# Two transformer layers: delta-rule mixer with routed experts, then modulated attention

A Trainium2 kernel in Tile, and a series of changes to it. Each change is traced through the code, then its result is given.

Stage a builds the first layer's mixer output and adds it to `x`. Stage c routes 256 tokens to 32 experts, handles tokens beyond 32 per expert in a loop under `tc.If(nov > 0)`, and runs the experts four at a time in eight units `u`. Stage d is the second layer, with attention over latent and context tokens and a feed-forward part. Weights stream through `load_block` into 8 KiB slots, eight under the tag `blk` and, for part of the expert weights in stage c, four under `rx`. Tile orders the engines from the tiles that each instruction reads and writes, and a new tile waits until a slot of its tag has been released by all its readers and writers.

## The inputs

The reference program's inputs, by name, type and shape:

~~~text
x: float32 [1, 256, 1024]
attn_norm: float32 [1, 1024]
w_in: float32 [1, 1024, 3592]
conv_w: float32 [1, 4, 1536]
A_log: float32 [1, 4]
dt_bias: float32 [1, 4]
gdn_norm: float32 [1, 128]
w_out: float32 [1, 1024, 1024]
ffn_norm: float32 [1, 1024]
w_group: float32 [1, 1024, 4]
w_router: float32 [1, 1024, 32]
w_gate: float32 [1, 4, 8, 1024, 256]
w_up: float32 [1, 4, 8, 1024, 256]
w_down: float32 [1, 4, 8, 256, 1024]
final_norm: float32 [1024]
c_2: float32 [1, 1024]
ctx_2: float32 [1, 256, 1024]
c_ctx_2: float32 [1024]
w_mod_2: float32 [1, 1024, 6144]
b_mod_2: float32 [1, 6144]
norm1_g_2: float32 [1, 1024]
w_in_2: float32 [1, 1024, 2304]
qn_a_2: float32 [1, 64]
kn_a_2: float32 [1, 64]
sink_a_2: float32 [1, 8]
qn_b_2: float32 [1, 64]
kn_b_2: float32 [1, 64]
rpb_b_2: float32 [1, 8, 15, 31]
on_a_2: float32 [1, 512]
on_b_2: float32 [1, 512]
w_out_2: float32 [1, 1024, 1024]
norm2_g_2: float32 [1, 1024]
w_gate_2: float32 [1, 1024, 2816]
w_up_2: float32 [1, 1024, 2816]
w_down_2: float32 [1, 2816, 1024]
~~~

## The kernel

This version passes the check below. Parts that the changes do not touch are left out, as marked.

~~~python
from contextlib import ExitStack
import numpy as np
import concourse.bass as bass
import concourse.tile as tile
from concourse import mybir
from concourse._compat import with_exitstack
F32 = mybir.dt.float32
F32R = mybir.dt.float32r
BF16 = mybir.dt.bfloat16
AF = mybir.ActivationFunctionType
ALU = mybir.AluOpType
AX = mybir.AxisListType
PSUM = bass.MemoryType.PSUM
P = 128
D = 1024
EPS = 1e-6
NEG = -1.0e30
C_ID, C_TRI = 0, 128
C_IO = 256
C_DN = C_IO + 32
C_SP = C_DN + 8
C_BM = C_SP + 1
C_SL = C_BM + 4
C_ROPE = C_SL + 2
C_CM = C_ROPE + 256
C_J = C_CM + 64
C_W = C_J + P
def constants():
# ... lines 29 to 53 left out
    for n in range(7):
        b = 1 << n
        same = (i[:, None] // (2 * b)) == (i[None, :] // (2 * b))
        m = same & ((i[:, None] // b) % 2 == 1) & ((i[None, :] // b) % 2 == 0)
        l[:, n] = m if n else m.T
    e = i[:32, None, None] == 4 * np.arange(8)[None, :, None] + (i // 32)[None, None, :]
    return {"cst": c, "lvl": l.reshape(P, -1), "cst2": e.reshape(32, -1).astype(np.float32)}
@with_exitstack
def tile_kernel(ctx: ExitStack, tc: tile.TileContext, I, out, dbg=None):
    nc = tc.nc
    PE, ACT, DVE, POOL, SP = nc.tensor, nc.scalar, nc.vector, nc.gpsimd, nc.sync
    const = ctx.enter_context(tc.tile_pool(name="const", bufs=1))
    ring = ctx.enter_context(tc.tile_pool(name="ring", bufs=NRING))
    pers = ctx.enter_context(tc.tile_pool(name="pers", bufs=1))
    pso = ctx.enter_context(tc.tile_pool(name="pso", bufs=1, space=PSUM))
    S_ = {}
    def open_stage(name, psum):
        st = ExitStack()
        S_["act"] = st.enter_context(tc.tile_pool(name="act_" + name, bufs=1, reuse_waits="tile"))
        if psum:
            S_["ps"] = st.enter_context(tc.tile_pool(name="ps_" + name, bufs=1, space=PSUM, reuse_waits="tile"))
        S_["banks"] = psum
        S_["tmp"] = S_["act"]
        S_["junk"] = {"a": ("g2", G2), "c": ("jk", 2), "d": ("prb2", 3)}[name]
        return st
    def at(shape, tag, name, bufs=1, dt=F32):
        return S_["act"].tile(shape, dt, tag=tag, name=name, bufs=bufs)
    def open_part(name, psum):
        st = ExitStack()
        S_["tmp"] = st.enter_context(tc.tile_pool(name="tmp_" + name, bufs=1, reuse_waits="tile"))
        S_["ps"] = st.enter_context(tc.tile_pool(name="ps_" + name, bufs=1, space=PSUM, reuse_waits="tile"))
        S_["banks"] = psum
        return st
    def tmp_(shape, tag, name, bufs=1, dt=F32):
        return S_["tmp"].tile(shape, dt, tag=tag, name=name, bufs=bufs)
    def pt_(shape, tag, name):
        return S_["ps"].tile(shape, F32, tag=tag, name=name, bufs=S_["banks"][tag])
    def psm(shape, name, tag="sm"):
        return pso.tile(shape, F32, tag=tag, name=name)
    def dump(name, ap):
        if dbg and name in dbg:
            SP.dma_start(dbg[name], ap)
    nblk = [0]
    def load_block(src, name, extra=0):
        nblk[0] += 1
        if extra and nblk[0] % (NRING + extra) < extra:
            t = at([P, 2048], "rx", name, bufs=extra)
        else:
            t = ring.tile([P, 2048], F32, tag="blk", name=name)
        v = t.rearrange("p (a b) -> p a b", a=src.shape[1])
        SP.dma_start(v, src)
        return v
    def cols(w, c0, n=256):
        return w[:, c0:c0 + n].rearrange("(p k) c -> p k c", k=8)
    def rows(w, r0):
        return w[r0:r0 + 256].rearrange("(k p) c -> p k c", p=P)
    def split_w(v, name):
        hi = at(list(v.shape), "whi", name + "h", bufs=2, dt=F32R)
        lo = at(list(v.shape), "wlo", name + "l", bufs=2, dt=F32R)
        ACT.activation(hi, v, AF.Copy)
        DVE.tensor_tensor(lo, v, hi, op=ALU.subtract)
        return hi, lo
    def mm3(ps, lh, ll, rh, rl, start, stop):
        PE.matmul(ps, lhsT=lh, rhs=rh, start=start, stop=False)
        PE.matmul(ps, lhsT=lh, rhs=rl, start=False, stop=False)
        PE.matmul(ps, lhsT=ll, rhs=rh, start=False, stop=stop)
    def bc(ap, n):
        return ap[..., None].to_broadcast(list(ap.shape) + [n])
    def bcast_dma(dst, src, n):
        POOL.dma_start(dst, bass.AP(tensor=src.tensor, offset=src.offset, ap=[[0, P], [1, n]]))
    def rstd_of(ssq, n, mean, eps, name):
        v = tmp_([P, n], "rv", name + "v", bufs=4)
        DVE.tensor_scalar(v, ssq, mean, eps, op0=ALU.mult, op1=ALU.add)
        r = tmp_([P, n], "rs", name, bufs=4)
        S_["pow"] = POOL.tensor_tensor(r, v, mhalf[:, :n], op=ALU.pow)
        return r
    def row_rstd(src, name):
        ssq = tmp_([P, 2], "ssq", name + "q", bufs=2)
        tag, n_ = S_["junk"]
        j0 = tmp_([P, D], tag, "jk0", bufs=n_, dt=BF16)
        j1 = tmp_([P, D], tag, "jk1", bufs=n_, dt=BF16)
        ACT.activation(j0, src[:, 0], AF.Square, accum_out=ssq[:, 0:1])
        DVE.scalar_tensor_tensor(j1, src[:, 1], 1.0, src[:, 1], op0=ALU.mult, op1=ALU.mult, accum_out=ssq[:, 1:2])
        return rstd_of(ssq, 2, 1.0 / D, EPS, name)
    def diags(r, name):
        dg = tmp_([P, 2, P], "dg", name, bufs=2)
        for tt in range(2):
            DVE.tensor_scalar(dg[:, tt], ident, r[:, tt:tt + 1], None, op0=ALU.mult)
        return dg
    def scaled_T(src, dg, tag):
        for kp in range(4):
            pt = pt_([P, 2, 256], tag, "pt")
            for kk in range(2):
                for tt in range(2):
                    PE.matmul(pt[:, kk, tt * P:(tt + 1) * P], lhsT=src[:, tt, 2 * kp + kk::8], rhs=dg[:, tt] if dg is not None else ident,
                              start=True, stop=True)
            for kk in range(2):
                yield 2 * kp + kk, pt[:, kk]
    stage = open_stage("a", {"pj": 2, "rec": 3, "tr": 1})
    cst = const.tile([P, C_W], F32)
    ident = cst[:, C_ID:C_ID + P]
    tri = cst[:, C_TRI:C_TRI + P]
    cols_ = const.tile([P, 4, 8], F32)
    gA, gF, gN1, gN2 = (cols_[:, i] for i in range(4))
    lvl = at([P, 7, P], "lvl", "lvl", dt=BF16)
    x = pers.tile([P, 2, D], F32, tag="x", name="x")
    xv = I["x"][0].rearrange("(a p) d -> p a d", p=P)
    for tt in range(2):
        SP.dma_start(x[:, tt], xv[:, tt])
    SP.dma_start(cst, I["cst"])
    SP.dma_start(gA, I["attn_norm"][0].rearrange("(p k) -> p k", k=8))
    ones1 = const.tile([P, 1], F32)
    DVE.memset(ones1, 1.0)
    mhalf = const.tile([P, 16], F32)
    DVE.memset(mhalf, -0.5)
    identb = const.tile([P, P], BF16)
    maskn = const.tile([P, P], BF16)
    maskc = const.tile([P, P], BF16)
# ... lines 172 to 182 left out
    with tc.issue_after(early):
# ... lines 184 to 187 left out
        agd = const.tile([P, 8], F32)
# ... lines 189 to 193 left out
        c2t = pers.tile([P, 2, 8], F32, tag="c2t", name="c2t")
        POOL.dma_start(c2t[:, 0], I["c_2"][0].rearrange("(p k) -> p k", k=8))
        POOL.dma_start(c2t[:, 1], I["c_ctx_2"].rearrange("(p k) -> p k", k=8))
        bmc = pers.tile([P, 6, 8], F32, tag="bmc", name="bmc")
# ... lines 198 to 202 left out
    cw = const.tile([P, 4, 12], F32)
    DVE.tensor_copy(cw.rearrange("p a b -> p (a b)"), pc)
    sc2t = pers.tile([P, 2, 8], F32, tag="sc2t", name="sc2t")
# ... lines 206 to 209 left out
    sil = pers.tile([P, 8, 2, 16], F32, tag="sil", name="sil")
# ... lines 211 to 214 left out
    mod = pers.tile([P, 6, 8, 2], F32, tag="mod", name="mod")
# ... lines 216 to 239 left out
    MODA = [0, 0, 1, 1, 2, 2, 2, 2, 2, 2, 2, 2, 2, 2]
    mods = mod_steps()
    def more_mod(n=1):
        for _ in range(n):
            next(mods, None)
    gT = {}
    def proj_T(c0, name):
        hi, lo = split_w(load_block(cols(w_in, c0), name), name)
        for c in range(2):
            pp_ = pt_([P, 256], "pj", name + "p")
            cs = slice(c * P, (c + 1) * P)
            for k in range(8):
                mm3(pp_, hi[:, k, cs], lo[:, k, cs], hth[:, k], htl[:, k], k == 0, k == 7)
            yield c, pp_
        more_mod(MODA.pop(0))
# ... lines 255 to 292 left out
    expA = const.tile([P, 4], F32)
# ... lines 294 to 336 left out
    BT, QT = {}, {}
# ... lines 338 to 353 left out
    TW = {}
    for blk in range(2):
        bi = 2 * blk
        W = at([P, 4, P], "g2", f"W{blk}", bufs=G2)
        T = at([P, 4, P], "g2", f"T{blk}", bufs=G2)
# ... lines 359 to 366 left out
    for n in range(1, 7):
        for blk in range(2):
            T, W = TW[blk]
# ... lines 370 to 372 left out
            U = at([P, 4, P], "g2", "U", bufs=G2)
# ... lines 374 to 422 left out
    DVE.scalar_tensor_tensor(cc, cc, 0.5, ro, op0=ALU.mult, op1=ALU.mult)
    def proj_tok(c0, name):
        hi, lo = split_w(load_block(cols(w_in, c0), name), name)
        p = pt_([P, 2, 256], "pj", name + "p")
        for tt in range(2):
            ts = slice(tt * P, (tt + 1) * P)
            for k in range(8):
                mm3(p[:, tt], hth[:, k, ts], htl[:, k, ts], hi[:, k], lo[:, k], k == 0, k == 7)
        more_mod(MODA.pop(0))
        return p
# ... lines 433 to 470 left out
    for m in range(4):
        prs = []
        st = mst[:, m]
        for s_ in range(2):
            rs = slice(64 * s_, 64 * s_ + 64)
            sc = pt_([P, 3, P], "rec", "sc")
            PE.matmul(sc[:, 0], lhsT=mqT[rs, m, 0:P], rhs=mkT[rs, m, 0:P], start=True, stop=False)
            PE.matmul(sc[:, 0], lhsT=identb, rhs=maskc, start=False, stop=True)
            s12 = sc[:, 1:3].rearrange("p a b -> p (a b)")
            PE.matmul(s12, lhsT=mqT[rs, m, P:256], rhs=mkT[rs, m], start=True, stop=False)
            PE.matmul(sc[:, 2], lhsT=identb, rhs=maskc, start=False, stop=True)
            pr_ = at([P, 3, P], "g2", "prb", bufs=G2)
            for qt, (a, b) in enumerate(((0, 1), (1, 3))):
# ... lines 484 to 490 left out
        for s_ in range(2):
            rs = slice(64 * s_, 64 * s_ + 64)
            dgm = at([P, 2, P], "dg", "dgm", bufs=2)
            for qt in range(2):
                DVE.tensor_scalar(dgm[:, qt], ident, st[:, 2, s_, qt:qt + 1], None, op0=ALU.mult)
            pt = pt_([P, 3, P], ("tr", "rec")[s_], "ptp")
            for j in range(3):
                PE.matmul(pt[:, j], lhsT=prs[s_][:, j], rhs=dgm[:, min(j, 1)], start=True, stop=True)
            pT = at([P, 3, P], "g2", "pTs", bufs=G2)
            (DVE.tensor_copy if s_ else ACT.copy)(pT, pt)
            vs = slice((2 * m + s_) * 64, (2 * m + s_) * 64 + 64)
            PE.matmul(pe_[rs], lhsT=mv[:, 0, vs], rhs=pT[:, 0:2].rearrange("p a b -> p (a b)"), start=True, stop=False)
            PE.matmul(pe_[rs, P:256], lhsT=mv[:, 1, vs], rhs=pT[:, 2], start=False, stop=True)
        ACT.activation(mixh[:, m], pe_, AF.Copy)
        DVE.tensor_tensor(mixl[:, m], pe_, mixh[:, m], op=ALU.subtract)
    po2 = [pt_([P, 512], ("pj", "pj", "rec", "rec")[i], f"po{i}") for i in range(4)]
    for n_, kb in enumerate((2, 3, 0, 1)):
        hi, lo = split_w(load_block(rows(I["w_out"][0], kb * 256), f"wo{kb}"), f"wo{kb}")
        for kk in range(2):
            k = 2 * kb + kk
            for tt in range(2):
                for nh in range(2):
                    ns = slice(nh * 512, nh * 512 + 512)
                    ts = slice(tt * P, (tt + 1) * P)
                    mm3(po2[2 * tt + nh], mixh[:, k, ts], mixl[:, k, ts], hi[:, kk, ns], lo[:, kk, ns],
                        n_ == 0 and kk == 0, n_ == 3 and kk == 1)
    for tt in range(2):
        for nh in range(2):
            ns = slice(nh * 512, nh * 512 + 512)
            DVE.tensor_tensor(x[:, tt, ns], x[:, tt, ns], po2[2 * tt + nh], op=ALU.add)
    dump("x1", x)
    stage.close()
    for _ in mods:
        pass
    stage = open_stage("c", None)
    part = open_part("c1", {"gu": 2, "y": 2, "tr": 1})
    wr = tmp_([P, 8, 36], "wr", "wr")
    ACT.dma_start(wr[:, :, 0:4], I["w_group"][0].rearrange("(p k) c -> p k c", k=8))
    ACT.dma_start(wr[:, :, 4:36], I["w_router"][0].rearrange("(p k) c -> p k c", k=8))
    esel = at([32, 8 * P], "esel", "esel", dt=BF16)
    POOL.dma_start(esel, I["cst2"])
    trisb = tmp_([P, P], "trisb", "trisb", dt=BF16)
    DVE.tensor_tensor(trisb, tri, ident, op=ALU.subtract)
    onesb = tmp_([P, P], "onesb", "onesb", dt=BF16)
    DVE.memset(onesb, 1.0)
    hT = tmp_([P, 8, 256], "hT", "hT")
    pl = psm([P, 2, 36], "pl")
    for k, p in scaled_T(x, None, "gu"):
        if k % 2:
            DVE.tensor_scalar(hT[:, k], p, gF[:, k:k + 1], None, op0=ALU.mult)
        else:
            ACT.activation(hT[:, k], p, AF.Copy, scale=gF[:, k:k + 1])
    r1 = row_rstd(x, "r1")
    pl36 = psm([36, 256], "pl36")
    for k in range(8):
        PE.matmul(pl36, lhsT=wr[:, k], rhs=hT[:, k], start=k == 0, stop=k == 7)
    l36 = tmp_([36, 256], "l36", "l36")
    DVE.tensor_copy(l36, pl36)
    pl = psm([P, 2, 36], "pl")
    for tt in range(2):
        PE.transpose(pl[:, tt], l36[:, tt * P:(tt + 1) * P], cst[:36, C_ID:C_ID + 36])
    ctr = [0]
    def sm(shape, name, dt=F32):
        ctr[0] += 1
        return tmp_(shape, f"{name}{ctr[0]}", name, dt=dt)
    L = sm([P, 2, 36], "L")
    for tt in range(2):
        DVE.tensor_scalar(L[:, tt], pl[:, tt], r1[:, tt:tt + 1], None, op0=ALU.mult)
    gl, el = L[:, :, 0:4], L[:, :, 4:36].rearrange("p a (g e) -> p a g e", g=4)
    dn4 = cst[:, C_DN + 4:C_DN + 8][:, None, :].to_broadcast([P, 2, 4])
    dn8 = cst[:, C_DN:C_DN + 8][:, None, :].to_broadcast([P, 2, 8])
    def first_max(v, n, dn, name):
        m = sm([P, 2], name + "m")
        DVE.tensor_reduce(m, v, axis=AX.X, op=ALU.max)
        e = sm([P, 2, n], name + "e")
        DVE.tensor_tensor(e, v, bc(m, n), op=ALU.is_equal)
        DVE.tensor_tensor(e, e, dn, op=ALU.mult)
        f = sm([P, 2], name + "f")
        DVE.tensor_reduce(f, e, axis=AX.X, op=ALU.max)
        o = sm([P, 2, n], name + "o")
        DVE.tensor_tensor(o, dn, bc(f, n), op=ALU.is_equal)
        return m, o
    gm, ohg = first_max(gl, 4, dn4, "g")
    ge = sm([P, 2, 4], "ge")
# ... lines 575 to 593 left out
    PE.matmul(prk[:, 0], lhsT=trisb, rhs=selb[:, 0], start=True, stop=True)
    PE.matmul(prk[:, 1], lhsT=onesb, rhs=selb[:, 0], start=True, stop=False)
    PE.matmul(prk[:, 1], lhsT=trisb, rhs=selb[:, 1], start=False, stop=True)
    rrp = at([P, 2, 32], "rrp", "rrp")
    DVE.scalar_tensor_tensor(rrp, prk, 1.0, sel, op0=ALU.add, op1=ALU.mult)
# ... lines 599 to 609 left out
    DVE.tensor_tensor(wth, wth, bc(den, 8), op=ALU.mult)
    comb = at([P, 2, 4, 8], "comb", "comb")
    for tt in range(2):
        DVE.tensor_tensor(comb[:, tt], bc(ohg[:, tt], 8), wth[:, tt][:, None, :].to_broadcast([P, 4, 8]), op=ALU.mult)
    comb = comb.rearrange("p a g e -> p a (g e)")
    ovm = sm([P, 2, 32], "ovm")
    DVE.tensor_scalar(ovm, rrp, 32.5, None, op0=ALU.is_gt)
    ovc = sm([P, 2, 32], "ovc")
    DVE.tensor_tensor(ovc, ovm, comb, op=ALU.mult)
    ovn = sm([P, 1], "ovn")
    DVE.tensor_reduce(ovn, ovm, axis=AX.XY, op=ALU.add)
    pov = psm([1, 1], "pov")
    PE.matmul(pov, lhsT=ovn, rhs=ones1, start=True, stop=True)
    ovi = sm([1, 1], "ovi", mybir.dt.int32)
    DVE.tensor_copy(ovi, pov)
    def wexp(w, e, k, name):
        return load_block(w[e // 8, e % 8].rearrange("(p k) c -> p k c", k=k), name, RX)
    wg_, wu_, wd_ = I["w_gate"][0], I["w_up"][0], I["w_down"][0]
    hs = tmp_([P, 2, D], "e8", "hs")
    hhi = at([P, 2, D], "hhi", "hhi", dt=F32R)
    hlo = at([P, 2, D], "hlo", "hlo", dt=F32R)
    S = at([P, 2, 32, 32], "S", "S", dt=F32R)
    io = cst[:, C_IO:C_IO + 32]
    for g in range(4):
        for tt in range(2):
            DVE.tensor_tensor(S[:, tt, 8 * g:8 * g + 8], io[:, None, :].to_broadcast([P, 8, 32]),
                              bc(rrp[:, tt, 8 * g:8 * g + 8], 32), op=ALU.is_equal)
    with tc.high_priority(offset=HP):
        for tt in range(2):
            DVE.tensor_scalar(hs[:, tt], x[:, tt], r1[:, tt:tt + 1], None, op0=ALU.mult)
            ACT.activation(hhi[:, tt], hs[:, tt], AF.Copy)
            DVE.tensor_tensor(hlo[:, tt], hs[:, tt], hhi[:, tt], op=ALU.subtract)
    S = S.rearrange("p a e s -> p a (e s)")
    kvw = {}
    first = [wexp(wg_, j, 8, "eg") for j in range(4)] + [wexp(wu_, j, 8, "eu") for j in range(4)] + [wexp(wd_, j, 2, "ed") for j in range(4)]
    nov = nc.values_load(ovi, min_val=0, max_val=512)
    with tc.If(nov > 0):
        with tc.For_i(0, 32, 1) as e:
            def wov(w, k):
                src = w.rearrange("g e (p k) c -> (g e) p k c", k=k)[bass.ds(e, 1)].rearrange("e p k c -> (e p) k c")
                v = tmp_([P, 2048], "ov", "ov", bufs=3).rearrange("p (a b) -> p a b", a=k)
                SP.dma_start(v, src)
                return v
            oc = tmp_([P, 2, 1], "oc", "oc")
            DVE.tensor_tensor(oc, ovc[:, :, bass.ds(e, 1)], r1[:, :, None], op=ALU.mult)
            wv = [wov(wg_, 8), wov(wu_, 8)]
            hids = []
            for tt in range(2):
                ts = slice(tt * P, (tt + 1) * P)
                pgu = pt_([P, 2, 256], "gu", "pgu")
                for half in range(2):
                    for k in range(8):
                        PE.matmul(pgu[:, half], lhsT=hT[:, k, ts], rhs=wv[half][:, k], start=k == 0, stop=k == 7)
                sg = tmp_([P, 256], "sg", "sg", bufs=2)
                ACT.activation(sg, pgu[:, 0], AF.Silu, scale=r1[:, tt:tt + 1])
                DVE.scalar_tensor_tensor(sg, sg, oc[:, tt], pgu[:, 1], op0=ALU.mult, op1=ALU.mult)
                pt = pt_([P, 2, P], "tr", "pth")
                for k2 in range(2):
                    PE.transpose(pt[:, k2], sg[:, k2::2], ident)
                hid = tmp_([P, 2, P], "hid", "hid", bufs=2)
                ACT.activation(hid, pt, AF.Copy)
                hids.append(hid)
            wd = wov(wd_, 2)
            for tt in range(2):
                for nh in range(2):
# ... lines 675 to 679 left out
    part.close()
    part = open_part("c2", {"gu": 2, "y": 2, "tr": 1, "cx": 1})
    def gather(g):
        xg = tmp_([P, 8, 256], "xg", f"xg{g}", bufs=2)
        for kp in range(4):
            p = pt_([P, 2, 256], "y", "pgat")
            for kk in range(2):
                k = 2 * kp + kk
                n = 0
                for tt in range(2):
                    for hx in (hhi, hlo):
                        PE.matmul(p[:, kk], lhsT=hx[:, tt, k::8], rhs=S[:, tt, g * 256:g * 256 + 256],
                                  start=n == 0, stop=n == 3)
                        n += 1
            for kk in range(2):
                k = 2 * kp + kk
                if kk:
                    DVE.tensor_scalar(xg[:, k], p[:, kk], gF[:, k:k + 1], None, op0=ALU.mult)
                else:
                    ACT.activation(xg[:, k], p[:, kk], AF.Copy, scale=gF[:, k:k + 1])
        return xg
# ... lines 701 to 722 left out
    ST = at([P, 8, 256], "ST", "ST", dt=F32R)
# ... lines 724 to 727 left out
    gq64 = pers.tile([P, 4, 64], F32, tag="gq64", name="gq64")
    for i, nm in enumerate(("qn_a_2", "kn_a_2", "qn_b_2", "kn_b_2")):
        bcast_dma(gq64[:, i], I[nm], 64)
    gcol = pers.tile([P, 4], F32, tag="gcol", name="gcol")
# ... lines 732 to 737 left out
    def head_norm(p, nh, dst, name):
        src = p.rearrange("p t (n d) -> p t n d", d=64)
        sq = tmp_([P, 2, nh, 64], "hsq", "hsq", bufs=2)
        ACT.activation(sq, src, AF.Square)
        ss = tmp_([P, 2, nh], "hss", "hss", bufs=4)
        DVE.tensor_reduce(ss, sq, axis=AX.X, op=ALU.add)
        r = rstd_of(ss.rearrange("p a b -> p (a b)"), 2 * nh, 1.0 / 64, EPS, name).rearrange("p (a b) -> p a b", a=2)
        DVE.tensor_tensor(dst, src, bc(r, 64), op=ALU.mult)
    rope = cst[:, C_ROPE:C_ROPE + 256].rearrange("p (t s c) -> p t s c", t=2, s=2)
    def do_rope(src, nh, i, dst):
        t2 = tmp_([P, 2, nh, 64], "hsq", "rt2", bufs=2)
        cosg, sing = rgt[:, i, :, 0], rgt[:, i, :, 1]
        for h in range(2):
            for b in range(2):
                o, i_ = 32 * h + 16 * b, 32 * h + 16 * (1 - b)
                DVE.tensor_tensor(t2[:, :, :, o:o + 16], src[:, :, :, i_:i_ + 16],
                                  sing[:, :, None, o:o + 16].to_broadcast([P, 2, nh, 16]), op=ALU.mult)
        DVE.tensor_tensor(dst, src, cosg[:, :, None, :].to_broadcast([P, 2, nh, 64]), op=ALU.mult)
        DVE.tensor_tensor(dst, dst, t2, op=ALU.add)
    def kv_a(p, s, tag):
        DVE.tensor_copy(va[s], p[:, :, P:256])
        kn_ = tmp_([P, 2, 2, 64], "qn_", "kn_", bufs=2)
        head_norm(p[:, :, 0:P], 2, kn_, "rka")
        if s == 0:
            kr = tmp_([P, 2, 2, 64], "qn_", "kr", bufs=2)
            do_rope(kn_, 2, 1, kr)
            kn_ = kr
        kd = tmp_([P, 2, 2, 2, 64], "kd", "kd")
        for tt in range(2):
            DVE.tensor_copy(kd[:, tt], kn_[:, tt][:, :, None, :].to_broadcast([P, 2, 2, 64]))
        pt = pt_([P, 2, 256], tag, "pka")
        for kvh in range(2):
            for tt in range(2):
                PE.transpose(pt[:, kvh, tt * P:(tt + 1) * P], kd[:, tt, kvh].rearrange("p a b -> p (a b)"), ident)
        if s == 0:
            ACT.activation(kTa[s], pt, AF.Copy)
        else:
            ACT.activation(kTa[s], pt, AF.Copy, scale=gcol[:, 1:2])
    def qk_heads(p, half, dst, gi, tag, rope_=False):
        n_ = tmp_([P, 2, 4, 64], "qn_", "qn_", bufs=2)
        head_norm(p, 4, n_, "rq")
        if rope_:
            n2 = tmp_([P, 2, 4, 64], "qn_", "qr_", bufs=2)
            do_rope(n_, 4, 0, n2)
            n_ = n2
        pt = pt_([P, 2, 256], tag, "pqk")
        for tt in range(2):
            for m in range(2):
                PE.transpose(pt[:, m, tt * P:(tt + 1) * P], n_[:, tt, 2 * m:2 * m + 2].rearrange("p a b -> p (a b)"), ident)
        if rope_:
            ACT.activation(dst[:, 2 * half:2 * half + 2], pt, AF.Copy)
        else:
            ACT.activation(dst[:, 2 * half:2 * half + 2], pt, AF.Copy, scale=gcol[:, gi:gi + 1])
    kTa, kTb, va, vb = [None] * 2, [None] * 2, [None] * 2, [None] * 2
    def kv_tiles(s, make):
        kTa[s] = make([P, 2, 256], f"kTa{s}")
        kTb[s] = make([P, 4, 256], f"kTb{s}")
        va[s] = make([P, 2, P], f"va{s}")
        vb[s] = make([P, 2, 512], f"vb{s}")
    kvc = ctx.enter_context(tc.tile_pool(name="kvc", bufs=1, side="right", reuse_waits="tile"))
    kv_tiles(1, lambda shape, nm: kvc.tile(shape, F32, tag=nm, name=nm))
    w_in2 = I["w_in_2"][0]
    for u in range(8):
        if u % 2 == 0 and u:
            xg = gather(u // 2)
        gw = first[:4] if u == 0 else [wexp(wg_, 4 * u + j, 8, "eg") for j in range(4)]
        uw = first[4:8] if u == 0 else [wexp(wu_, 4 * u + j, 8, "eu") for j in range(4)]
        dw = first[8:] if u == 0 else [wexp(wd_, 4 * u + j, 2, "ed") for j in range(4)]
        if u == 7:
            for c0 in (512, 1280, 1536, 1792, 2048):
                kvw[c0] = load_block(cols(w_in2, c0), f"kv{c0}")
        pgu = pt_([P, 2, 256], "gu", "pgu")
        o = (u % 2) * P
        for half, ww in ((0, gw), (1, uw)):
            for k in range(8):
                for j in range(4):
                    PE.matmul(pgu[32 * j:32 * j + 32, half], lhsT=xg[:, k, o + 32 * j:o + 32 * j + 32], rhs=ww[j][:, k],
                              start=k == 0, stop=k == 7)
        sg = tmp_([P, 256], "sg", "sg", bufs=2)
        ACT.activation(sg, pgu[:, 0], AF.Silu)
        DVE.scalar_tensor_tensor(sg, sg, cwt[:, u:u + 1], pgu[:, 1], op0=ALU.mult, op1=ALU.mult)
        pt = pt_([P, 2, P], "tr", "pth")
        for k2 in range(2):
            PE.transpose(pt[:, k2], sg[:, k2::2], ident)
        hid = tmp_([P, 2, P], "hid", "hid", bufs=2)
        ACT.activation(hid, pt, AF.Copy)
        yh = tmp_([P, 2, 512], "yh", "yh", dt=F32R)
        yl = tmp_([P, 2, 512], "yl", "yl", dt=F32R)
        for nh in range(2):
            py = pt_([P, 512], "y", "pyd")
            for k2 in range(2):
                for j in range(4):
                    PE.matmul(py[32 * j:32 * j + 32], lhsT=hid[:, k2, 32 * j:32 * j + 32],
                              rhs=dw[j][:, k2, nh * 512:nh * 512 + 512], start=k2 == 0, stop=k2 == 1)
            ACT.activation(yh[:, nh], py, AF.Copy)
            DVE.tensor_tensor(yl[:, nh], py, yh[:, nh], op=ALU.subtract)
            for tt in range(2):
                p = psm([P, 512], "psc", ("sm", "mo")[tt])
                PE.matmul(p, lhsT=ST[:, u, tt * P:(tt + 1) * P], rhs=yh[:, nh], start=True, stop=False)
                PE.matmul(p, lhsT=ST[:, u, tt * P:(tt + 1) * P], rhs=yl[:, nh], start=False, stop=True)
                ns = slice(nh * 512, nh * 512 + 512)
                DVE.tensor_tensor(x[:, tt, ns], x[:, tt, ns], p, op=ALU.add)
        if u == 6:
            cx = tmp_([P, 2, D], "xg", "cx", bufs=2)
            for tt in range(2):
                SP.dma_start(cx[:, tt], I["ctx_2"][0][tt * P:(tt + 1) * P])
            dg = diags(row_rstd(cx, "rc"), "dgc")
            hcT = at([P, 8, 256], "hhi", "hcT")
            for k, p in scaled_T(cx, dg, "cx"):
                DVE.tensor_scalar(hcT[:, k], p, mod[:, 1, k, 1:2], mod[:, 0, k, 1:2], op0=ALU.mult, op1=ALU.add)
    def proj_ctx(c0, name):
        p = pt_([P, 2, 256], "cx", name + "p")
        for tt in range(2):
            for k in range(8):
                PE.matmul(p[:, tt], lhsT=hcT[:, k, tt * P:(tt + 1) * P], rhs=kvw[c0][:, k], start=k == 0, stop=k == 7)
        return p
    kv_a(proj_ctx(512, "cka"), 1, "tr")
    for half in range(2):
        qk_heads(proj_ctx(1280 + 256 * half, "ckb"), half, kTb[1], 3, "tr")
    for half in range(2):
        DVE.tensor_copy(vb[1][:, :, half * 256:half * 256 + 256], proj_ctx(1792 + 256 * half, "cvb"))
    part.close()
    stage.close()
    stage = open_stage("d", {"big": 4, "tr": 2})
    fB = at([P, D], "g1B", "fB")
    bcast_dma(fB, I["final_norm"], D)
    r2 = row_rstd(x, "r2")
    for tt in range(2):
        DVE.scalar_tensor_tensor(x[:, tt], x[:, tt], r2[:, tt:tt + 1], fB, op0=ALU.mult, op1=ALU.mult)
    dump("X", x)
    rgt = at([P, 2, 2, 2, 64], "rg", "rg")
    for i in range(2):
        for tt in range(2):
            DVE.tensor_tensor(rgt[:, i, tt, 0], rope[:, tt, 0], gq64[:, i], op=ALU.mult)
            rs_ = rope[:, tt, 1].rearrange("p (h b c) -> p h b c", h=2, b=2)
            ro_ = rgt[:, i, tt, 1].rearrange("p (h b c) -> p h b c", h=2, b=2)
# ... lines 874 to 889 left out
    for half, row0 in ((0, 5), (1, 4)):
        for h in range(8):
            SP.dma_start(bias[64 * half:64 * half + 64, h],
                           bass.AP(tensor=rpb.tensor, offset=rpb.offset + h * 465 + row0 * 31 - 48,
                                   ap=[[1, 64], [31, 6], [1, 64]]))
    def mod_T(src, name, g, sh):
        dg = diags(row_rstd(src, name), "dg" + name)
        hi = at([P, 8, 256], "hth", "hi" + name, dt=F32R)
        lo = at([P, 8, 256], "htl", "lo" + name, dt=F32R)
        for k, p in scaled_T(src, dg, "tr"):
            t = at([P, 256], "mt", "mt", bufs=3)
            DVE.tensor_scalar(t, p, g[:, k, 0:1], sh[:, k, 0:1], op0=ALU.mult, op1=ALU.add)
            ACT.activation(hi[:, k], t, AF.Copy)
            DVE.tensor_tensor(lo[:, k], t, hi[:, k], op=ALU.subtract)
        return hi, lo
    hth, htl = mod_T(x, "rl", mod[:, 1], mod[:, 0])
    def row_bc(col, tag, name):
        t = at([P, D], tag, name)
        v = t.rearrange("p (q k) -> p k q", k=8)
        for kb in range(2):
            p = pt_([P, 4, P], "big", "prb")
            for k in range(4):
                PE.matmul(p[:, k], lhsT=col[:, 4 * kb + k:4 * kb + k + 1].to_broadcast([P, P]), rhs=ident, start=True, stop=True)
            ACT.activation(v[:, 4 * kb:4 * kb + 4], p, AF.Copy)
        return t
    kv_tiles(0, lambda shape, nm: at(shape, nm, nm))
    qTa = at([P, 4, 256], "qTa", "qTa")
    qTb = at([P, 4, 256], "qTb", "qTb")
    def proj_lat(c0, name):
        hi, lo = split_w(kvw[c0] if c0 in kvw else load_block(cols(w_in2, c0), name), name)
        p = pt_([P, 2, 256], "big", name + "p")
        for tt in range(2):
            ts = slice(tt * P, (tt + 1) * P)
            for k in range(8):
                mm3(p[:, tt], hth[:, k, ts], htl[:, k, ts], hi[:, k], lo[:, k], k == 0, k == 7)
        return p
    kv_a(proj_lat(512, "lka"), 0, "tr")
    for half in range(2):
# ... lines 928 to 1010 left out
    for typ in range(2):
        pq_ = [pt_([P, 512], "big", f"pq{i}") for i in range(4)]
        for kb in range(2 * typ, 2 * typ + 2):
            hi, lo = split_w(load_block(rows(w_out2, kb * 256), f"wq{kb}"), f"wq{kb}")
            for kk in range(2):
                k = 2 * kb + kk
# ... lines 1017 to 1021 left out
        for tt in range(2):
            for nh in range(2):
                ns = slice(nh * 512, nh * 512 + 512)
                rr = rab[:, 2 * typ + tt:2 * typ + tt + 1]
                if typ == 0:
                    ACT.activation(tmp[:, tt, ns], pq_[2 * tt + nh], AF.Copy, scale=rr)
                else:
                    DVE.scalar_tensor_tensor(tmp[:, tt, ns], pq_[2 * tt + nh], rr, tmp[:, tt, ns], op0=ALU.mult, op1=ALU.add)
                    DVE.tensor_tensor(tmp[:, tt, ns], tmp[:, tt, ns], g1B[:, ns], op=ALU.mult)
                    DVE.tensor_tensor(x[:, tt, ns], x[:, tt, ns], tmp[:, tt, ns], op=ALU.add)
    g2B = row_bc(mod[:, 5, :, 0], "qTa", "g2B")
    hth, htl = mod_T(x, "rf", mod[:, 4], mod[:, 3])
    pf_ = [pt_([P, 512], "big", f"pf{i}") for i in range(4)]
    def ffn_up(b):
        ps_ = []
        for nm, w in (("fg", I["w_gate_2"][0]), ("fu", I["w_up_2"][0])):
            hi, lo = split_w(load_block(cols(w, 256 * b), nm), nm)
            p = pt_([P, 2, 256], "tr", "p" + nm)
            for c in range(2):
                cs = slice(c * P, (c + 1) * P)
# ... lines 1042 to 1050 left out
        DVE.tensor_tensor(fl, sg, fh, op=ALU.subtract)
        return fh, fl
    def ffn_down(b, fh, fl):
        dh, dl = split_w(load_block(rows(I["w_down_2"][0], 256 * b), "fd"), "fd")
        for c in range(2):
            for tt in range(2):
                for nh in range(2):
                    ns = slice(nh * 512, nh * 512 + 512)
                    ts = slice(tt * P, (tt + 1) * P)
                    mm3(pf_[2 * tt + nh], fh[:, c, ts], fl[:, c, ts], dh[:, c, ns], dl[:, c, ns],
                        b == 0 and c == 0, b == 10 and c == 1)
    prev = ffn_up(0)
    for b in range(1, 12):
        nxt = ffn_up(b) if b < 11 else None
        ffn_down(b - 1, *prev)
        prev = nxt
    for tt in range(2):
        for nh in range(2):
            ns = slice(nh * 512, nh * 512 + 512)
            DVE.tensor_tensor(tmp[:, tt, ns], pf_[2 * tt + nh], g2B[:, ns], op=ALU.mult)
            DVE.tensor_tensor(x[:, tt, ns], x[:, tt, ns], tmp[:, tt, ns], op=ALU.add)
            SP.dma_start(out[0][tt * P:(tt + 1) * P, ns], x[:, tt, ns])
    stage.close()
NRING = 8
RX = 4
G2 = 15
HP = 0
_INS = ['x', 'attn_norm', 'w_in', 'conv_w', 'A_log', 'dt_bias', 'gdn_norm', 'w_out', 'ffn_norm',
        'w_group', 'w_router', 'w_gate', 'w_up', 'w_down', 'final_norm', 'c_2', 'ctx_2', 'c_ctx_2',
        'w_mod_2', 'b_mod_2', 'norm1_g_2', 'w_in_2', 'qn_a_2', 'kn_a_2', 'sink_a_2', 'qn_b_2',
        'kn_b_2', 'rpb_b_2', 'on_a_2', 'on_b_2', 'w_out_2', 'norm2_g_2', 'w_gate_2', 'w_up_2', 'w_down_2']
_OUTS = [((1, 256, 1024), 'float32')]
def kernel(**inputs):
    import numpy as _np
    import concourse.bacc as _bacc
    import concourse.tile as _tile
    from concourse import mybir as _mybir
    from concourse.bass_utils import run_bass_kernel_spmd as _run
    nc = _bacc.Bacc("TRN2", target_bir_lowering=False, num_devices=1)
    arrays, args = {}, {}
    given = {name: inputs[name] for name in _INS}
    given.update(constants())
    for name, value in given.items():
        a = _np.ascontiguousarray(value)
        arrays[f"in_{name}_dram"] = a
        args[name] = nc.dram_tensor(f"in_{name}_dram", a.shape, _mybir.dt.from_np(a.dtype), kind="ExternalInput").ap()
    shape, dtype = _OUTS[0]
    out = nc.dram_tensor("out_0_dram", shape, _mybir.dt.from_np(_np.dtype(dtype)), kind="ExternalOutput").ap()
    with _tile.TileContext(nc, schedule_with_timeline_sim=True) as tc:
        tile_kernel(tc, args, out)
    r = _run(nc, [arrays], core_ids=[0])
    return r.results[0]["out_0_dram"]
~~~

## The check

Each version is built for the chip and then run in the instruction-level simulator with its race detector on. The run must end, and the outputs must be finite and agree with the reference within bounds. A version can fail by a data race (a PSUM bank conflict among them), a semaphore race, a deadlock, NaN or inf, wrong values, a read of memory that it has not written, or a refusal by the build. The simulator fills memory that was never written with NaN and refuses most reads of bytes that still belong to an earlier tile. Tile gives a tile its slot at its first write; tiles of one tag take their slots in the order in which the code first writes them, while other ready work may be reordered; a deadlock over slots is found when the kernel is built.

## Change 1, to the kernel above

~~~diff
--- before.py
+++ after.py
@@ -93,11 +93,9 @@
     def dump(name, ap):
         if dbg and name in dbg:
             SP.dma_start(dbg[name], ap)
-    nblk = [0]
-    def load_block(src, name, extra=0):
-        nblk[0] += 1
-        if extra and nblk[0] % (NRING + extra) < extra:
-            t = at([P, 2048], "rx", name, bufs=extra)
+    def load_block(src, name, extra=False):
+        if extra:
+            t = at([P, 2048], "rx", name, bufs=RX)
         else:
             t = ring.tile([P, 2048], F32, tag="blk", name=name)
         v = t.rearrange("p (a b) -> p a b", a=src.shape[1])
@@ -622,9 +620,11 @@
     PE.matmul(pov, lhsT=ovn, rhs=ones1, start=True, stop=True)
     ovi = sm([1, 1], "ovi", mybir.dt.int32)
     DVE.tensor_copy(ovi, pov)
+    wg_, wu_, wd_ = I["w_gate"][0], I["w_up"][0], I["w_down"][0]
+    nexp = [0]
     def wexp(w, e, k, name):
-        return load_block(w[e // 8, e % 8].rearrange("(p k) c -> p k c", k=k), name, RX)
-    wg_, wu_, wd_ = I["w_gate"][0], I["w_up"][0], I["w_down"][0]
+        nexp[0] += 1
+        return load_block(w[e // 8, e % 8].rearrange("(p k) c -> p k c", k=k), name, nexp[0] % (3 if e < 20 else 2) == 0)
     hs = tmp_([P, 2, D], "e8", "hs")
     hhi = at([P, 2, D], "hhi", "hhi", dt=F32R)
     hlo = at([P, 2, D], "hlo", "hlo", dt=F32R)
@@ -797,15 +797,44 @@
     kvc = ctx.enter_context(tc.tile_pool(name="kvc", bufs=1, side="right", reuse_waits="tile"))
     kv_tiles(1, lambda shape, nm: kvc.tile(shape, F32, tag=nm, name=nm))
     w_in2 = I["w_in_2"][0]
+    def ctx_norm():
+        cx = load_block(I["ctx_2"][0].rearrange("(a p) d -> p a d", p=P), "cx")
+        dg = diags(row_rstd(cx, "rc"), "dgc")
+        t = at([P, 8, 256], "hhi", "hcT")
+        for k, p in scaled_T(cx, dg, "cx"):
+            DVE.tensor_scalar(t[:, k], p, mod[:, 1, k, 1:2], mod[:, 0, k, 1:2], op0=ALU.mult, op1=ALU.add)
+        return t
+    def proj_ctx(c0, name):
+        p = pt_([P, 2, 256], "cx", name + "p")
+        for tt in range(2):
+            for k in range(8):
+                PE.matmul(p[:, tt], lhsT=hcT[:, k, tt * P:(tt + 1) * P], rhs=kvw[c0][:, k], start=k == 0, stop=k == 7)
+        return p
+    def ctx_heads():
+        kv_a(proj_ctx(512, "cka"), 1, "tr")
+        yield
+        for half in range(2):
+            qk_heads(proj_ctx(1280 + 256 * half, "ckb"), half, kTb[1], 3, "tr")
+            yield
+        for half in range(2):
+            DVE.tensor_copy(vb[1][:, :, half * 256:half * 256 + 256], proj_ctx(1792 + 256 * half, "cvb"))
+            yield
+    ctxh = ctx_heads()
     for u in range(8):
-        if u % 2 == 0 and u:
-            xg = gather(u // 2)
+        if u == 2:
+            xg = gather(1)
+        if u == 4:
+            xg, xg3 = gather(2), gather(3)
+            hcT = ctx_norm()
+        if u == 6:
+            xg = xg3
+        if u >= 5:
+            for c0 in ((512, 1280), (1536, 1792), (2048,))[u - 5]:
+                kvw[c0] = load_block(cols(w_in2, c0), f"kv{c0}")
+                next(ctxh)
         gw = first[:4] if u == 0 else [wexp(wg_, 4 * u + j, 8, "eg") for j in range(4)]
         uw = first[4:8] if u == 0 else [wexp(wu_, 4 * u + j, 8, "eu") for j in range(4)]
         dw = first[8:] if u == 0 else [wexp(wd_, 4 * u + j, 2, "ed") for j in range(4)]
-        if u == 7:
-            for c0 in (512, 1280, 1536, 1792, 2048):
-                kvw[c0] = load_block(cols(w_in2, c0), f"kv{c0}")
         pgu = pt_([P, 2, 256], "gu", "pgu")
         o = (u % 2) * P
         for half, ww in ((0, gw), (1, uw)):
@@ -837,25 +866,6 @@
                 PE.matmul(p, lhsT=ST[:, u, tt * P:(tt + 1) * P], rhs=yl[:, nh], start=False, stop=True)
                 ns = slice(nh * 512, nh * 512 + 512)
                 DVE.tensor_tensor(x[:, tt, ns], x[:, tt, ns], p, op=ALU.add)
-        if u == 6:
-            cx = tmp_([P, 2, D], "xg", "cx", bufs=2)
-            for tt in range(2):
-                SP.dma_start(cx[:, tt], I["ctx_2"][0][tt * P:(tt + 1) * P])
-            dg = diags(row_rstd(cx, "rc"), "dgc")
-            hcT = at([P, 8, 256], "hhi", "hcT")
-            for k, p in scaled_T(cx, dg, "cx"):
-                DVE.tensor_scalar(hcT[:, k], p, mod[:, 1, k, 1:2], mod[:, 0, k, 1:2], op0=ALU.mult, op1=ALU.add)
-    def proj_ctx(c0, name):
-        p = pt_([P, 2, 256], "cx", name + "p")
-        for tt in range(2):
-            for k in range(8):
-                PE.matmul(p[:, tt], lhsT=hcT[:, k, tt * P:(tt + 1) * P], rhs=kvw[c0][:, k], start=k == 0, stop=k == 7)
-        return p
-    kv_a(proj_ctx(512, "cka"), 1, "tr")
-    for half in range(2):
-        qk_heads(proj_ctx(1280 + 256 * half, "ckb"), half, kTb[1], 3, "tr")
-    for half in range(2):
-        DVE.tensor_copy(vb[1][:, :, half * 256:half * 256 + 256], proj_ctx(1792 + 256 * half, "cvb"))
     part.close()
     stage.close()
     stage = open_stage("d", {"big": 4, "tr": 2})
~~~

The change picks `rx` or `blk` by an expert-block counter, gathers groups 2 and 3 together, and spreads the context norm and projections over `u` 4 to 7. Two things are to be checked: whether the ring slots left beside the `kvw` blocks held until stage d can feed the remaining expert weights, and whether `hcT` takes the `hhi` slot only after the last `gather` has read `hhi`.

`wexp` sends every third block to `rx` below `e = 20` and every second one from there. Units 0 to 4 thus use eight `blk` and four `rx` blocks per twelve, which matches `NRING = 8` and `RX = 4`. `proj_lat` reads the `kvw` blocks in stage d, so they hold two `blk` slots at `u == 5`, four at 6 and five at 7; six, four and three remain. From `u == 5` each set of four that a `j` loop reads together splits into two `blk` and two `rx` blocks. Two fit in three, and a later set waits for the reads of earlier sets, which do not need it.

`hhi` has one slot. `gather(1)` runs at `u == 2`, and `gather(2), gather(3)` stand on the line before `hcT = ctx_norm()`, so the first write of `hcT` waits for `gather(3)`'s matmuls. Their two `xg` slots come from tiles last read in units 1 and 3, and `cx` now sits in `blk`.

The five `next(ctxh)` calls reach the three `yield` lines five times in all, each call after the load of the block it reads.

Verdict: it passes the check.

Result: the version passed the check.

## Change 2, on top of change 1

~~~diff
--- before.py
+++ after.py
@@ -620,11 +620,9 @@
     PE.matmul(pov, lhsT=ovn, rhs=ones1, start=True, stop=True)
     ovi = sm([1, 1], "ovi", mybir.dt.int32)
     DVE.tensor_copy(ovi, pov)
+    def wexp(w, e, k, name):
+        return load_block(w[e // 8, e % 8].rearrange("(p k) c -> p k c", k=k), name, RX)
     wg_, wu_, wd_ = I["w_gate"][0], I["w_up"][0], I["w_down"][0]
-    nexp = [0]
-    def wexp(w, e, k, name):
-        nexp[0] += 1
-        return load_block(w[e // 8, e % 8].rearrange("(p k) c -> p k c", k=k), name, nexp[0] % (3 if e < 20 else 2) == 0)
     hs = tmp_([P, 2, D], "e8", "hs")
     hhi = at([P, 2, D], "hhi", "hhi", dt=F32R)
     hlo = at([P, 2, D], "hlo", "hlo", dt=F32R)
~~~

The change removes the `nexp` counter and passes `RX` as `extra`, so `load_block` places every expert weight block under the tag `rx`. Two things are to be checked: whether the four `rx` slots can serve the twelve blocks of `first`, loaded ahead of `tc.If` and read after it, and whether the four tiles that each `j` loop reads together can all be resident in `rx`.

`load_block` tests `extra` for truth, so `RX` sends all 96 expert blocks to `rx`, which has `bufs=RX`, four slots. The four `eg` blocks of `first` fill them, and the `eu` and `ed` writes have no slot yet. A slot is given at the first write, so those eight loads stay back while other ready work goes ahead. The `tc.If` body loads its own `ov` tiles and reads `hT`, `r1` and `ovc`, nothing from `rx`, so it does not wait for them. After it, the first half of unit 0 reads only `gw` and `xg`. Its matmuls at `k == 7` free the four slots for `eu`, and the second half frees them for `ed`.

The loops over `k` and `j` read `ww[0]` to `ww[3]` at every `k`, so a set must be resident as a whole: four tiles, four slots. Blocks enter `rx` in code order, so no `uw` tile can take a slot that `gw` still lacks.

The ring takes `cx` and five `kvw` blocks in this part, at most six of its eight slots.

Verdict: it passes the check.

Result: the version passed the check.

## Change 3, on top of change 1

~~~diff
--- before.py
+++ after.py
@@ -93,9 +93,11 @@
     def dump(name, ap):
         if dbg and name in dbg:
             SP.dma_start(dbg[name], ap)
-    def load_block(src, name, extra=False):
-        if extra:
-            t = at([P, 2048], "rx", name, bufs=RX)
+    nblk = [0]
+    def load_block(src, name, extra=0):
+        nblk[0] += 1
+        if extra and nblk[0] % (NRING + extra) < extra:
+            t = at([P, 2048], "rx", name, bufs=extra)
         else:
             t = ring.tile([P, 2048], F32, tag="blk", name=name)
         v = t.rearrange("p (a b) -> p a b", a=src.shape[1])
~~~

The change restores the `nblk` counter in `load_block`, taking `extra` as buffer count and modulus term, while `wexp` still passes the result of a comparison. Two things are to be checked: whether that value of `extra` gives `rx` the slots and the share of blocks that `wexp` relies on, and whether all twelve blocks of `first` find slots in `blk` and `rx` before `tc.If`.

`wexp` passes a comparison, so `extra` is `True` or `False`. `True` counts as 1: `bufs=extra` gives `rx` one slot, and the test becomes `nblk[0] % 9 < 1`. A picked block now reaches `rx` only when its load number is a multiple of nine, where `wexp` relied on four slots and half of the blocks from `e = 20`.

Of the twelve blocks of `first` at most two are multiples of nine, so ten or more share eight `blk` slots. The `ed` writes that find no slot wait for the reads of `gw`, which need no `ed` block, so no circle forms there.

At `u == 7` five `kvw` blocks hold `blk` until `proj_lat` in stage d, and three slots remain. Picked blocks alternate and multiples of nine alternate in parity, so at most one of the twelve goes to `rx`. Unless it falls in `gw`, which moves the same jam to `uw`, three `eg` tiles take the slots and the fourth waits. They are freed after `k == 7`, yet at `k == 0` the `j == 3` matmul needs the fourth. The reads that would free the `kvw` slots are `split_w` calls in stage d, whose `whi` and `wlo` tiles come from a pool opened after `stage.close()` ends this unit's pool.

Verdict: it deadlocks.

Result: the version deadlocked.

~~~text
DeadlockException: Deadlock detected!
Tile eg_3913 (needed by I-3914, InstDMACopy from kernel.py::104) is waiting for a slot of tag 'blk' of pool 'ring' (bufs=8); all of that tag's slots are held by eg_3907, eg_3909, eg_3911, kv1280_3523, kv1536_3695, kv1792_3730, kv2048_3887, kv512_3484.
If the tiles on a line above must be live at the same time, raise bufs= for their tag or give some of them another tag.
  line 1111, in kernel: with _tile.TileContext(nc, schedule_with_timeline_sim=True) as tc:
~~~

## Change 4, to the kernel above

~~~diff
--- before.py
+++ after.py
@@ -801,8 +801,8 @@
         if u % 2 == 0 and u:
             xg = gather(u // 2)
         gw = first[:4] if u == 0 else [wexp(wg_, 4 * u + j, 8, "eg") for j in range(4)]
-        uw = first[4:8] if u == 0 else [wexp(wu_, 4 * u + j, 8, "eu") for j in range(4)]
-        dw = first[8:] if u == 0 else [wexp(wd_, 4 * u + j, 2, "ed") for j in range(4)]
+        uw = first[4:] if u == 0 else [wexp(wu_, 4 * u + j, 8, "eu") for j in range(4)]
+        dw = [wexp(wd_, 4 * u + j, 2, "ed") for j in range(4)]
         if u == 7:
             for c0 in (512, 1280, 1536, 1792, 2048):
                 kvw[c0] = load_block(cols(w_in2, c0), f"kv{c0}")
@@ -838,7 +838,7 @@
                 ns = slice(nh * 512, nh * 512 + 512)
                 DVE.tensor_tensor(x[:, tt, ns], x[:, tt, ns], p, op=ALU.add)
         if u == 6:
-            cx = tmp_([P, 2, D], "xg", "cx", bufs=2)
+            cx = tmp_([P, 2, D], "cxx", "cx")
             for tt in range(2):
                 SP.dma_start(cx[:, tt], I["ctx_2"][0][tt * P:(tt + 1) * P])
             dg = diags(row_rstd(cx, "rc"), "dgc")
@@ -1072,9 +1072,10 @@
             SP.dma_start(out[0][tt * P:(tt + 1) * P, ns], x[:, tt, ns])
     stage.close()
 NRING = 8
-RX = 4
+RX = 1
 G2 = 15
 HP = 0
+MODA = 1
 _INS = ['x', 'attn_norm', 'w_in', 'conv_w', 'A_log', 'dt_bias', 'gdn_norm', 'w_out', 'ffn_norm',
         'w_group', 'w_router', 'w_gate', 'w_up', 'w_down', 'final_norm', 'c_2', 'ctx_2', 'c_ctx_2',
         'w_mod_2', 'b_mod_2', 'norm1_g_2', 'w_in_2', 'qn_a_2', 'kn_a_2', 'sink_a_2', 'qn_b_2',
~~~

The change cuts `RX` to 1, loads unit 0's `dw` inside the loop, gives `cx` its own tag `cxx`, and adds a module-level `MODA`. Two things are to be checked: whether the eight blocks of `first` that unit 0 reads all find slots before `tc.If`, and whether at `u == 7`, with five `kvw` blocks held, `blk` and `rx` can hold each set of four weights read together.

`first` still makes twelve `wexp` calls. With `RX` at 1, `load_block` sends a block to `rx` when `nblk[0]` is a multiple of nine. The eight `eg` and `eu` blocks are consecutive loads, so at most one goes to the single `rx` slot and at most eight to the eight of `blk`: all fit before `tc.If`. `uw = first[4:]` has eight entries, but `ww[j]` reads the first four. Unit 0 loads its `ed` blocks again; of the earlier four copies only the one sent to `rx` must wait for a slot that the reads of `gw` free, and no matmul of the unit needs their data.

At `u == 7` the twelve weight loads stand ahead of the loop that fills `kvw`, and `blk` slots are given in code order. No `kvw` block can hold a slot that a weight block still lacks. A set of four needs at most four of eight `blk` slots and one of `rx`.

`cxx` adds 8 KiB per partition to stage c, where `rx` gives up 24 KiB. `MODA` inside `tile_kernel` is a local list, so the module's integer is never popped.

Verdict: it passes the check.

Result: the version passed the check.
